# A change to a kernel

A Trainium2 kernel in raw Bass. Each change is traced through the code before it is run; then its result is given, and at the end why.

## The inputs

From the reference program:

~~~python
D_MODEL = 1024
BATCH = 1
SEQ = 512
DEPTH = 2
GRID_W = 64
CTX_LEN = 256
N_MIXERS = 3
N_MOD = 9
D_FF = 2816
EPS = 1e-6
N_FOURIER_GROUPS = 4
D_CONV = D_MODEL
CONV_K = 31
N_HEADS = 16
HEAD_DIM = D_MODEL // N_HEADS
WIN_R = 8
WIN_C = 16
Q_BLOCK_C = 16
K_BAND_C = 32
N_COL_BLOCKS = GRID_W // Q_BLOCK_C
NEG_INF = -1e30
N_LAYERS_A = len(range(0, DEPTH, N_MIXERS))
N_LAYERS_B = len(range(1, DEPTH, N_MIXERS))
N_LAYERS_C = len(range(2, DEPTH, N_MIXERS))
kernel_name = "hybrid_fnet_conformer_natten_prefix_dit"
_drawn_inputs = setup_inputs
def setup_inputs(seed: int = 0) -> dict:
    key = jax.random.key(seed)
    ks = jax.random.split(key, 24)
    D = D_MODEL
    def nrm(k, shape, s):
        return jax.random.normal(k, shape, jnp.float32) * s
    return {
        "x": nrm(ks[0], (BATCH, SEQ, D), 1.0),
        "c": nrm(ks[1], (BATCH, D), 1.0),
        "ctx": nrm(ks[2], (BATCH, CTX_LEN, D), 1.0),
        "c_ctx": nrm(ks[3], (D,), 1.0),
        "w_mod": nrm(ks[4], (DEPTH, D, N_MOD * D), 0.5 * D ** -0.5),
        "b_mod": nrm(ks[5], (DEPTH, N_MOD * D), 0.02),
        "w_ff_in": nrm(ks[6], (DEPTH, 2, D, 2 * D_FF), D ** -0.5),
        "w_ff_out": nrm(ks[7], (DEPTH, 2, D_FF, D), D_FF ** -0.5),
        "fnet_w_out": nrm(ks[8], (N_LAYERS_A, D, D), D ** -0.5),
        "fnet_b_out": nrm(ks[9], (N_LAYERS_A, D), 0.02),
        "conv_w_in": nrm(ks[10], (N_LAYERS_B, D, 2 * D_CONV), D ** -0.5),
        "conv_b_in": nrm(ks[11], (N_LAYERS_B, 2 * D_CONV), 0.02),
        "conv_w_dw": nrm(ks[12], (N_LAYERS_B, CONV_K, D_CONV), CONV_K ** -0.5),
        "conv_b_dw": nrm(ks[13], (N_LAYERS_B, D_CONV), 0.02),
        "conv_ln_g": 1.0 + nrm(ks[14], (N_LAYERS_B, D_CONV), 0.02),
        "conv_ln_b": nrm(ks[15], (N_LAYERS_B, D_CONV), 0.02),
        "conv_w_out": nrm(ks[16], (N_LAYERS_B, D_CONV, D), D_CONV ** -0.5),
        "conv_b_out": nrm(ks[17], (N_LAYERS_B, D), 0.02),
        "na_w_qkv": nrm(ks[18], (N_LAYERS_C, D, 3 * D), D ** -0.5),
        "na_q_gain": 1.0 + nrm(ks[19], (N_LAYERS_C, HEAD_DIM), 0.02),
        "na_k_gain": 1.0 + nrm(ks[20], (N_LAYERS_C, HEAD_DIM), 0.02),
        "na_rpb": nrm(ks[21], (N_LAYERS_C, N_HEADS, 2 * WIN_R - 1, 2 * WIN_C - 1), 0.1),
        "na_w_o": nrm(ks[22], (N_LAYERS_C, D, D), D ** -0.5),
    }
def setup_inputs(seed=0):
    import zlib
    import numpy as np
    out = dict(_drawn_inputs(seed))
    spreads = {}
    factors = {'fnet_b_out': 8.0,
     'conv_b_in': 8.0,
     'conv_b_dw': 8.0,
     'conv_ln_g': 8.0,
     'conv_ln_b': 8.0,
     'conv_b_out': 8.0}
    for name, (base, spread) in spreads.items():
        noise = np.random.default_rng([zlib.crc32(name.encode()), seed]).standard_normal(out[name].shape)
        drawn = base * np.exp(spread * noise) if base else spread * noise
        out[name] = __import__('jax').numpy.asarray(drawn.astype(out[name].dtype))
    for name, factor in factors.items():
        out[name] = (out[name] * factor).astype(out[name].dtype)
    return out
~~~

## The kernel

This version passes the check below. Parts that the changes do not touch are left out, as marked.

~~~python
from contextlib import ExitStack
import numpy as np
import concourse.bass as bass
from concourse import mybir
F32 = mybir.dt.float32
F32R = mybir.dt.float32r
ALU = mybir.AluOpType
ACT = mybir.ActivationFunctionType
P = 128
EPS = 1e-6
N_GROUPS = 4
def hybrid_backbone(nc, x, c, w_mod, b_mod, w_ff_in, w_ff_out, fnet_w_out, fnet_b_out, conv_w_in,
                    conv_b_in, conv_w_dw, conv_b_dw, conv_ln_g, conv_ln_b, conv_w_out, conv_b_out,
                    dft_pair, dft_tail, out):
    T = x.shape[1]
    D = x.shape[2]
    KD = D // P
    TC = T // P
    FF = w_ff_out.shape[2]
    NI = FF // (2 * P)
    TAPS = conv_w_dw.shape[1]
    HALO = TAPS // 2
    NV = 9
    MU = 512
    UC = MU // P
    NMU = NV * D // MU
    GW = D // N_GROUPS
    assert T == 512 and D == 1024 and FF == NI * 2 * P and NI % 2 == 1 and GW == 2 * P
    HEAD = 4
    ROWS = 2 * NMU
    HEAD_ROW = ROWS - HEAD
    FF_UNIT0 = [HEAD, HEAD + NI + 1, HEAD + 2 * (NI + 1), None]
    UNIT_STEPS = [NI - 1, NI - 1, 2 * NMU - FF_UNIT0[2] - 2]
    LOOP_STEPS = [4, 4, 2, 4]
    assert NI == 11 and UNIT_STEPS[2] == 6
# ... lines 36 to 39 left out
    POOL_TAPS = [list(range(e, e + p)) for e, p in SPLIT]
    DVE_TAPS = [list(range(e + p, TAPS)) for e, p in SPLIT]
    assert sum(e - NE for e, _ in SPLIT) <= 13
    def before(ch, taps, less=0):
# ... lines 44 to 46 left out
    FF_PHASE = [FFA, FFB, FFC, FFD]
# ... lines 48 to 55 left out
    for ph, f in ((FFA, 0), (FNET, None), (FFB, 1), (FFC, 2), (CONV, None), (FFD, 3)):
        nxt = ph + 1
        if f is not None:
# ... lines 59 to 74 left out
    PAIR = {FFA: 0, FNET: NI, FFB: NI + 3, FFC: 2 * NI + 3, CONV: 3 * NI + 3, FFD: 3 * NI + 9}
    TAIL = {FFA: 0, FNET: NI, FFB: NI + 1, FFC: 2 * NI + 1, FFD: 3 * NI + 1}
    HB = {"x": 0, FFA: KD}
# ... lines 78 to 84 left out
    NORM_PROJ = {2: FNET, 6: CONV}
    HALF_ADDS = KD - 2
    HT = T // 2
    HALF = [slice(0, HT), slice(HT, T)]
    def last_round_h(f):
        return HB[FF_PHASE[f]] + KD * (NI - 1)
    def h_ready(n, hf, o):
        if n in NORM_FF:
            return last_round_h(NORM_FF[n]) + KD * hf + o + 1
        first = HB[NORM_PROJ[n]]
        return first + o + 1 if o < KD - 2 else first + KD - 2 + 2 * hf + (o - KD + 2) + 1
    MOD_CALLS = [(0, 2, 0), (2, 4, HEAD), (4, NI + 3, HEAD + 2), (NI + 3, NI + 5, NI + 5),
                 (NI + 5, 2 * NI + 4, NI + 7), (2 * NI + 4, 2 * NMU - 2, 2 * NI + 6)]
    MOD_T_BANK = [0, 6, 0, 6, 0, 0]
    GATE_MOD = [3, 5, 6, 7]
# ... lines 100 to 102 left out
    OUT_ORDER = [(2 * hf + t, half) for hf in range(2) for half in range(2) for t in range(2)]
    OUT_BY_ACT = [0, 1, 2, 3, 5, 7]
    ctx = ExitStack()
    with ctx:
        def sb(name, shape, dt=F32):
            return ctx.enter_context(nc.sbuf_tensor(name, shape, dt))
        def sem(name):
            return ctx.enter_context(nc.semaphore(name))
        h = sb("h", [P, KD, T])
        a_hi = sb("a_hi", [P, KD, T], F32R)
        a_lo = sb("a_lo", [P, KD, T], F32R)
        p_hi = sb("p_hi", [P, 2, 2, T], F32R)
        p_lo = sb("p_lo", [P, 2, 2, T], F32R)
# ... lines 116 to 119 left out
        raw_mod = sb("raw_mod", [P, 2, 4, MU])
        mod_acc = sb("mod_acc", [P, MU])
        mod_acc_hi = sb("mod_acc_hi", [P, MU], F32R)
        mod_acc_lo = sb("mod_acc_lo", [P, MU], F32R)
        tmp_a = sb("tmp_a", [P, 2, T])
        tmp_b = sb("tmp_b", [P, 2, T])
        tmp_c = sb("tmp_c", [P, 2, T])
        sq_sum = sb("sq_sum", [P, T])
        u_pad = sb("u_pad", [P, 3, T + 2 * HALO])
# ... lines 129 to 139 left out
        silu_c = sb("silu_c", [P, KD])
# ... lines 141 to 146 left out
        vec_rows = tmp_c[0:64, 1, 0:P]
        bmod_rows = tmp_c[0:NV * KD, 0, 0:2 * P].rearrange("k (l p) -> k l p", l=2)
        wdw_rows = raw_down[0:TAPS, 0:KD]
        y_conv = raw_mod[:].rearrange("p a b n -> p (a b) n")
        y_hi = p_hi[:].rearrange("p a b n -> p (a b) n")
        y_lo = p_lo[:].rearrange("p a b n -> p (a b) n")
        extra_taps = [tmp_b[:].rearrange("p a n -> p (a n)")[:, m * P:(m + 1) * P] for m in range(8)]
        extra_taps += [mod_acc[:, m * P:(m + 1) * P] for m in range(4)] + [tap_last[:]]
        pool_acc = tmp_c
        pool_term = raw_down[:].rearrange("p a n -> p (a n)").rearrange("p (s n) -> p s n", s=TERMS)
        diag = tmp_b[:, 0].rearrange("p (t n) -> p t n", t=TC)
        x_rows = raw_mod[:].rearrange("p a b n -> p (a b n)").rearrange("p (t d) -> p t d", t=TC)
        out_rows = [raw_pair[s][:].rearrange("p a b n -> p (a b n)").rearrange("p (t d) -> p t d", t=TC)
                    for s in range(2)]
        slot_rows = [raw_pair[s][:].rearrange("p a b n -> p (a b n)").rearrange("p (k n) -> p k n", k=KD)
                     for s in range(2)]
        head_rows = [slot_rows[1], slot_rows[1], slot_rows[0], raw_mod[:].rearrange("p a b n -> p (a b) n")]
        C_COL, B_IN, B_DW, LN_G, LN_B, B_OUT, B_FNET = 0, 8, 24, 32, 40, 48, 56
        ps = [ctx.enter_context(nc.psum_tensor(f"bank{b}", [P, 512], F32)) for b in range(8)]
        TOK_BANK, RSTD_BANK, MEAN_BANK, MOD_BANK, Y_SUM_BANK = 4, 5, 6, 7, 7
        HEAD_BANK = {2: 2, 3: 3}
        HALF_BANK = {1: (3, 5), 2: (4, 5), 3: (3, 5), 4: (3, 5), 6: (4, 5)}
        def tok_bank(n, hf):
            return ps[HALF_BANK[n][hf]][:, 0:2]
        def half_tmp(k):
# ... lines 172 to 177 stand in the diff
        s_x_in = sem("x_loaded")
        s_head_in = [sem(f"head_half_loaded{n}") for n in range(2 * HEAD)]
        s_pair_in = [sem(f"pair_loaded{s}") for s in range(2)]
        s_down_in = sem("down_loaded")
        s_mod_in = [sem(f"mod_half_loaded{n}") for n in range(2)]
        s_out = sem("out_stored")
        s_const = sem("constants_ready")
        s_c_t = sem("c_transposed")
        s_vec_t = sem("vec_transposed")
        s_vec = sem("vec_ready")
        s_silu_c = sem("silu_c_ready")
        s_take = sem("chunk_for_h_ready")
        s_h = sem("h_chunk_updated")
# ... lines 191 to 196 stand in the diff
        s_mod_split = sem("mod_split_ready")
        s_mod_sum = sem("mod_summed")
        s_mod_row = sem("mod_rows_updated")
        s_mod_t = sem("mod_transposed")
        s_mod = sem("mod_ready")
        s_gate = sem("gate_ready")
        s_gu = sem("gate_up_ready")
        s_silu = sem("silu_ready")
        s_prod = sem("product_ready")
        s_p_hi = sem("p_hi_ready")
        s_p = sem("p_ready")
        s_center = sem("centered_ready")
        s_sq = sem("square_ready")
        s_sq_sum = sem("squares_added")
        s_tok = sem("token_sums")
        s_std = sem("token_std")
        s_rstd = sem("token_rstd")
        s_diag = sem("diag_ready")
        s_rb = sem("rstd_broadcast")
        s_t = sem("normed_ready")
        s_a_hi = sem("a_hi_ready")
        s_a_full = sem("a_full_ready")
        s_a = sem("a_ready")
        s_half_sq = [sem(f"half_square_ready{hf}") for hf in range(2)]
        s_half_add = [sem(f"half_squares_added{hf}") for hf in range(2)]
# ... lines 222 to 263 left out
        def _(sp):
# ... lines 265 to 283 left out
            def mod_unit(layer, col):
                v = w_mod[layer].rearrange("(k p) n -> p k n", p=P)
                return [v[:, 4 * half:4 * half + 4, bass.ds(col, MU)] for half in range(2)]
            def mod_loads(unit, layer, col):
                for half, src in enumerate(mod_unit(layer, col)):
                    sp.wait_ge(s_mod_mac, unit * 8 - 24 + 4 * (half + 1))
                    sp.dma_start(raw_mod[:, half], src).then_inc(s_mod_in[half], 16)
            for t in range(TC):
                sp.dma_start(x_rows[:, t], x[0, t * P:(t + 1) * P, :]).then_inc(s_x_in, 16)
            def head_load(unit):
                for half, src in enumerate(mod_unit(0, unit * MU)):
                    sp.dma_start(head_rows[unit][:, 4 * half:4 * half + 4], src).then_inc(
                        s_head_in[2 * unit + half], 16)
# ... lines 297 to 300 left out
            sp.wait_ge(s_mod_mac, KD)
# ... lines 302 to 305 left out
            for half, src in enumerate(mod_unit(0, HEAD * MU)):
                sp.dma_start(raw_mod[:, half], src).then_inc(s_mod_in[half], 16)
            sp.wait_ge(s_mod_mac, 2 * KD)
# ... lines 309 to 311 left out
            def ff_step(f, i, unit, layer, col, load_up):
                if load_up is not None:
# ... lines 314 to 322 left out
                if unit is not None:
                    mod_loads(unit, layer, col)
            def feed_forward(f, next_pairs):
                first = PAIR[FF_PHASE[f]]
                u0 = FF_UNIT0[f]
                if u0 is not None:
                    layer, j0 = layer_unit(u0 + 1)
                    ff_step(f, 0, u0 + 1, layer, j0 * MU, lambda: ff_pair(f, 2, first + 2))
                    layer, j0 = layer_unit(u0 + 2)
                    mod_loads(u0 + 2, layer, j0 * MU)
                    layer, j0 = layer_unit(u0 + 3)
                else:
                    ff_step(f, 0, None, 0, 0, lambda: ff_pair(f, 2, first + 2))
                def step(i, odd, with_unit):
                    load_up = lambda: ff_pair(f, i + 2, first + 3 + odd)
                    if with_unit:
                        ff_step(f, i, i + (u0 + 2), layer, i * MU + (j0 - 1) * MU, load_up)
                    else:
                        ff_step(f, i, None, 0, 0, load_up)
                with sp.Fori(0, LOOP_STEPS[f]) as r:
                    for odd in range(2):
                        step(r * 2 + (1 + odd), odd, f < 3)
                for i in range(1 + 2 * LOOP_STEPS[f], NI - 2):
                    step(i, (i - 1) % 2, i < UNIT_STEPS[f])
                for n, i in enumerate((NI - 2, NI - 1)):
                    load_up = next_pairs[n] if next_pairs else None
                    if f < 2:
                        unit = u0 + 2 + i
# ... lines 351 to 381 left out
            for n, (t, half) in enumerate(OUT_ORDER):
                sp.wait_ge(s_out_row, n + 1)
                sp.dma_start(out[0, t * P:(t + 1) * P, half * 512:(half + 1) * 512],
                             out_rows[0][:, t, half * 512:(half + 1) * 512]).then_inc(s_out, 16)
            sp.wait_ge(s_out, 16 * 2 * TC)
        @block.gpsimd
        def _(pool):
            pool.memset(ident[:], 0.0).then_inc(s_const, 1)
            pool.memset(ones[:], 1.0).then_inc(s_const, 1)
            pool.memset(mean_w[:], 1.0 / D).then_inc(s_const, 1)
            pool.memset(eps_col[:], EPS).then_inc(s_const, 1)
            pool.memset(u_pad[:], 0.0).then_inc(s_const, 1)
            pool.memset(ones_r[:].bitcast(F32), 1.0).then_inc(s_const, 1)
            pool.memset(mod_rows[:], 0.0).then_inc(s_const, 1)
            pool.wait_ge(s_const, 7)
            pool.affine_select(out=ident[:], in_=ident[:], compare_op=ALU.not_equal, fill=1.0, base=0,
                               pattern=[[-1, P]], channel_multiplier=1).then_inc(s_const, 1)
            def square_add(n, hf, o):
                hs, r = HALF[hf], HN.index(n)
                pool.wait_ge(s_half_sq[hf], KD * r + o + 1)
                if o == 1:
                    pool.tensor_tensor(sq_sum[:, hs], tmp_a[:, 0, hs], tmp_a[:, 1, hs],
                                       ALU.add).then_inc(s_half_add[hf], 1)
                else:
                    pool.wait_ge(s_half_add[hf], HALF_ADDS * r + o - 1)
                    pool.tensor_tensor(sq_sum[:, hs], sq_sum[:, hs], tmp_a[:, o % 2, hs],
                                       ALU.add).then_inc(s_half_add[hf], 1)
            def ff_square_adds(n):
                for hf in range(2):
                    for o in range(1, KD - 1):
                        square_add(n, hf, o)
            def project_square_adds(n):
                for o in range(1, KD - 2):
                    for hf in range(2):
# ... lines 416 to 424 stand in the diff
                acc = pool_acc[:, ch % 2]
                for j in range(len(POOL_TAPS[ch]) - 1):
                    term = before(ch, POOL_TAPS) + j + 1
                    pool.wait_ge(s_term, term + 1)
                    if j == 0:
                        if ch >= 2:
                            pool.wait_ge(s_tap, before(ch - 2, DVE_TAPS) + 2)
                        pool.tensor_tensor(acc, pool_term[:, (term - 1) % TERMS], pool_term[:, term % TERMS],
                                           ALU.add).then_inc(s_pool_tap, 1)
                    else:
                        pool.wait_ge(s_pool_tap, adds)
                        pool.tensor_tensor(acc, acc, pool_term[:, term % TERMS], ALU.add).then_inc(s_pool_tap, 1)
                    adds += 1
            project_square_adds(6)
        @block.scalar
        def _(act):
            def pair_hi(unit, pair, j):
                b = unit[0]
                act.wait_ge(s_pair_in[pair % 2], 32 * (pair // 2 + 1))
                act.activation(w_hi[b][:], raw_pair[pair % 2][:, :, j, :], ACT.Copy).then_inc(s_w_hi[b], 1)
            def down_hi(b, loads):
                act.wait_ge(s_down_in, loads)
                act.activation(w_hi[b][:], raw_down[:], ACT.Copy).then_inc(s_w_hi[b], 1)
            def mod_hi(unit, sum_before=False):
                act.wait_ge(s_mod_mac, unit * 8 + 8)
                if sum_before:
                    act.wait_ge(s_mod_sum, unit)
                act.activation(mod_acc_hi[:], mod_acc[:], ACT.Copy).then_inc(s_mod_hi, 1)
# ... lines 453 to 498 left out
            def ff_norm(n, layer, v, next_hi_unit, among=None):
# ... lines 500 to 512 left out
                if among is None:
# ... lines 514 to 550 left out
            def gated(f, i, ch, par):
                silu(f, i, ch)
                product_hi(f, i, ch, par)
# ... lines 554 to 556 left out
            def product_hi(f, i, ch, par):
                act.wait_ge(s_prod, i * 2 + (2 * NI * f + ch + 1))
                act.activation(p_hi[:, par, ch], tmp_b[:, ch], ACT.Copy).then_inc(s_p_hi, 1)
            def next_hi(f, i, ch, par):
                pair = PAIR[FF_PHASE[f]] + par + 1
                act.wait_ge(s_pair_in[pair % 2], (i - par) * 16 + 32 * (pair // 2 + 1))
                b = UP[f][ch][0]
                act.activation(w_hi[b][:], raw_pair[pair % 2][:, :, ch, :], ACT.Copy).then_inc(s_w_hi[b], 1)
            def ff_step(f, i, par, unit, last_step, next_unit):
# ... lines 566 to 569 left out
                if unit is not None and sum_first:
                    mod_hi(unit, sum_before=True)
                gated(f, i, 0, par)
                if last_step:
                    down_hi(DOWN_LAST[f][0], 16 * (TAIL[FF_PHASE[f]] + NI))
                else:
                    next_hi(f, i, 0, par)
                if unit is not None and not sum_first:
                    mod_hi(unit)
                gated(f, i, 1, par)
                if not last_step:
                    next_hi(f, i, 1, par)
                elif next_unit is not None:
                    pair_hi(next_unit[0], next_unit[1], 0)
            def feed_forward(f, next_unit):
                u0 = FF_UNIT0[f]
# ... lines 586 to 588 left out
                if u0 is not None:
                    mod_hi(u0 - 2)
# ... lines 591 to 593 left out
                if u0 is not None:
                    mod_hi(u0 - 1, sum_before=True)
                def step(i, par, with_unit):
                    ff_step(f, i, par, i + (u0 - 1) if with_unit else None, isinstance(i, int) and i == NI - 1,
                            next_unit)
                step(1, 1, f < 3)
                with act.Fori(0, LOOP_STEPS[f]) as r:
                    for odd in range(2):
                        step(r * 2 + (2 + odd), odd, f < 3)
                for i in range(2 + 2 * LOOP_STEPS[f], NI):
                    step(i, i % 2, f < 3 and i <= UNIT_STEPS[f])
# ... lines 605 to 612 left out
            act.activation(silu_c[:], ps[MOD_BANK][:, C_COL:C_COL + KD], ACT.Silu).then_inc(s_silu_c, 1)
# ... lines 614 to 616 left out
            act.wait_ge(s_mod, 2)
# ... lines 618 to 661 left out
            for ch in range(KD):
# ... lines 663 to 669 left out
                for j, tap in enumerate(POOL_TAPS[ch]):
                    term = before(ch, POOL_TAPS) + j
                    if term >= TERMS:
                        old = term - TERMS
                        c0 = max(k for k in range(ch + 1) if before(k, POOL_TAPS) <= old)
                        act.wait_ge(s_pool_tap, before(c0, POOL_TAPS, 1) + max(old - before(c0, POOL_TAPS), 1))
                    act.activation(pool_term[:, term % TERMS], u_pad[:, ch % 3, tap:tap + T], ACT.Identity,
# ... lines 677 to 694 left out
            for n, (t, half) in enumerate(OUT_ORDER):
                if n in OUT_BY_ACT:
# ... lines 697 to 699 left out
                    act.activation(out_rows[0][:, t, half * 512:(half + 1) * 512],
                                   ps[n % 4][:], ACT.Copy).then_inc(s_out_row, 1)
        @block.vector
        def _(dve):
            def pair_lo(unit, pair, j):
                b, use = unit
                dve.wait_ge(s_w_hi[b], use + 1)
                dve.tensor_tensor(w_lo[b][:], raw_pair[pair % 2][:, :, j, :], w_hi[b][:].bitcast(F32),
                                  ALU.subtract).then_inc(s_w[b], 1)
            def down_lo(unit):
                b, use = unit
                dve.wait_ge(s_w_hi[b], use + 1)
                dve.tensor_tensor(w_lo[b][:], raw_down[:], w_hi[b][:].bitcast(F32),
                                  ALU.subtract).then_inc(s_w[b], 1)
            def mod_mac(unit, half_ready, rows):
                for k in range(KD):
                    if k % 4 == 0:
                        half_ready(k // 4)
                    if k == 0:
                        if isinstance(unit, int) and unit > 0:
                            dve.wait_ge(s_mod_split, unit)
                        dve.tensor_scalar(mod_acc[:], rows(k), silu_c[:, 0:1], None,
                                          ALU.mult).then_inc(s_mod_mac, 1)
                    else:
                        dve.wait_ge(s_mod_mac, unit * 8 + k)
                        dve.scalar_tensor_tensor(out=mod_acc[:], in0=rows(k), scalar=silu_c[:, k:k + 1],
                                                 in1=mod_acc[:], op0=ALU.mult,
                                                 op1=ALU.add).then_inc(s_mod_mac, 1)
            def mod_lo(unit):
# ... lines 729 to 740 stand in the diff
                    dve.wait_ge(s_mod_row, unit)
                dve.scalar_tensor_tensor(out=mod_rows[:], in0=ps[MOD_BANK][0:ROWS, :],
                                         scalar=ident[0:ROWS, bass.ds(unit, 1)], in1=mod_rows[:],
                                         op0=ALU.mult, op1=ALU.add).then_inc(s_mod_row, 1)
            def mod_columns(call):
                dve.wait_ge(s_mod_t, call + 1)
                row_range_columns(call, *MOD_CALLS[call])
                if call == 0:
                    row_range_columns(call, ROWS - 2, ROWS, 2)
            def row_range_columns(call, row0, row1, unit0):
                n = row1 - row0
                cols = [v[:].rearrange("p l n -> p (l n)")[:, unit0 * UC:(unit0 + n) * UC].rearrange(
# ... lines 753 to 760 stand in the diff
                q = n // 5
                dve.wait_ge(s_sq, KD * q + o + 1)
                if o == 1:
                    dve.tensor_tensor(sq_sum[:], tmp_a[:, 0], tmp_a[:, 1], ALU.add).then_inc(s_sq_sum, 1)
                else:
                    dve.wait_ge(s_sq_sum, ADDS * q + o - 1)
                    dve.tensor_tensor(sq_sum[:], sq_sum[:], tmp_a[:, o % 2], ALU.add).then_inc(s_sq_sum, 1)
            def token_rstd(n):
                q = n // 5
                dve.wait_ge(s_std, q + 1)
                dve.reciprocal(tok_rstd[:], tok_std[:]).then_inc(s_rstd, 1)
                dve.wait_ge(s_rstd, q + 1)
                for t in range(TC):
                    dve.tensor_scalar(diag[:, t], ident[:], tok_rstd[:, t:t + 1], None,
                                      ALU.mult).then_inc(s_diag, 1)
            def normed(n, src, after=()):
                q = n // 5
                def lo(k):
                    dve.wait_ge(s_a_full, KD * q + k + 1)
                    dve.tensor_tensor(a_lo[:, k], tmp_c[:, k % 2], a_hi[:, k].bitcast(F32),
                                      ALU.subtract).then_inc(s_a, 1)
                    for at, work in after:
                        if at == k:
                            work()
                dve.wait_ge(s_rb, q + 1)
                for k in range(KD):
                    if k >= 2:
                        dve.wait_ge(s_a_full, KD * q + k - 1)
                    dve.tensor_tensor(tmp_b[:, k % 2], src[:, k], ps[RSTD_BANK][:], ALU.mult).then_inc(s_t, 1)
# ... lines 790 to 792 left out
            def half_rstd(n, hf):
# ... lines 794 to 798 left out
                for t in range(2 * hf, 2 * hf + 2):
                    dve.tensor_scalar(diag[:, t], ident[:], tok_rstd[:, t:t + 1], None,
                                      ALU.mult).then_inc(s_half_diag[hf], 1)
            def half_normed(n, hf, k, layer, v):
                hs, r = HALF[hf], HN.index(n)
                if k == 0:
                    dve.wait_ge(s_half_rb[hf], r + 1)
                    dve.wait_ge(s_mod, NORM_MOD[r])
# ... lines 807 to 811 left out
                dve.scalar_tensor_tensor(out=half_tmp(k)[:, hs], in0=h[:, k, hs],
                                         scalar=mod[:, layer, (v + 1) * KD + k:(v + 1) * KD + k + 1],
                                         in1=sq_sum[:, hs] if copied else rstd_bank(n, hf), op0=ALU.mult, op1=ALU.mult).then_inc(s_half_t[hf], 1)
            def half_lo(n, hf, k, layer, v):
                hs = HALF[hf]
                dve.wait_ge(s_half_hi[hf], KD * HN.index(n) + k + 1)
                dve.scalar_tensor_tensor(out=a_lo[:, k, hs], in0=half_tmp(k)[:, hs],
                                         scalar=mod[:, layer, v * KD + k:v * KD + k + 1],
                                         in1=a_hi[:, k, hs].bitcast(F32), op0=ALU.add,
                                         op1=ALU.subtract).then_inc(s_half_a[hf], 1)
# ... lines 822 to 827 left out
            def ff_norm(n, layer, v, call, next_lo_unit, among=None):
# ... lines 829 to 844 left out
                if among is None:
# ... lines 846 to 859 left out
                among()
                half_chunks(n, 0, range(6, 8), layer, v)
                half_chunks(n, 1, range(6, 8), layer, v)
            def gated(f, i, ch, par):
                gate_product(f, i, ch)
                product_lo(f, i, ch, par)
            def gate_product(f, i, ch):
                dve.wait_ge(s_silu, i * 2 + (2 * NI * f + ch + 1))
                dve.tensor_tensor(tmp_b[:, ch], tmp_a[:, ch], ps[2 * ch + 1][:], ALU.mult).then_inc(s_prod, 1)
            def product_lo(f, i, ch, par):
                dve.wait_ge(s_p_hi, i * 2 + (2 * NI * f + ch + 1))
                dve.tensor_tensor(p_lo[:, par, ch], tmp_b[:, ch], p_hi[:, par, ch].bitcast(F32),
                                  ALU.subtract).then_inc(s_p, 1)
            def flush(f, done, d):
                dve.wait_ge(s_take, done * KD + (HB[FF_PHASE[f]] + d + 1))
                dve.scalar_tensor_tensor(out=h[:, d], in0=ps[4 + d % 4][:], scalar=half_gate[:, f, d:d + 1],
                                         in1=h[:, d], op0=ALU.mult, op1=ALU.add).then_inc(s_h, 1)
            def flush_half(f, hf, d):
                hs = HALF[hf]
                dve.wait_ge(s_take, last_round_h(f) + KD * hf + d + 1)
                dve.scalar_tensor_tensor(out=h[:, d, hs], in0=ps[4 + d % 4][:, hs], scalar=half_gate[:, f, d:d + 1],
                                         in1=h[:, d, hs], op0=ALU.mult, op1=ALU.add).then_inc(s_h, 1)
            def next_lo(f, i, ch, par):
                b, use = UP[f][ch]
                pair_lo((b, i + (use + 1)), PAIR[FF_PHASE[f]] + par + 1, ch)
            def ff_step(f, i, par, unit, last_step, next_unit, after_down):
# ... lines 886 to 902 stand in the diff
                for d in range(KD):
                    flush(f, i - 1, d)
                if not last_step:
                    next_lo(f, i, 1, par)
                elif next_unit is not None:
# ... lines 908 to 927 stand in the diff
                    if f < 2:
                        mod_columns(1 + 2 * f)
                    la, v = f // 2, 2 if f % 2 == 0 else 8
                    dve.wait_ge(s_mod, GATE_MOD[f])
                    dve.tensor_scalar(half_gate[:, f], mod[:, la, v * KD:(v + 1) * KD], 0.5, None,
                                      ALU.mult).then_inc(s_gate, 1)
                    dve.wait_ge(s_gate, f + 1)
                def step(i, par, with_unit, after_down=None):
                    ff_step(f, i, par, i + (u0 - 1) if with_unit else None, isinstance(i, int) and i == NI - 1,
                            next_unit, after_down)
                step(1, 1, f < 3, gate_columns)
                with dve.Fori(0, LOOP_STEPS[f]) as r:
                    for odd in range(2):
                        step(r * 2 + (2 + odd), odd, f < 3)
                for i in range(2 + 2 * LOOP_STEPS[f], NI):
                    step(i, i % 2, f < 3 and i <= UNIT_STEPS[f])
            def project(n, layer, v, after, first_lo_unit):
                ph = NORM_PROJ[n]
                def update(e):
                    o, hf = PROJ[e]
                    d, hs = WO_ORDER[o], slice(0, T) if hf is None else HALF[hf]
                    dve.wait_ge(s_take, HB[ph] + e + 1)
                    dve.scalar_tensor_tensor(out=h[:, d, hs], in0=ps[o % 4][:, hs],
                                             scalar=mod[:, layer, 5 * KD + d:5 * KD + d + 1], in1=h[:, d, hs],
                                             op0=ALU.mult, op1=ALU.add).then_inc(s_h, 1)
                for o in range(KD - 2):
# ... lines 954 to 973 left out
            def add_mixer_bias(layer, col):
                dve.wait_ge(s_mod, (4, 7)[layer])
                dve.tensor_tensor(mix_bias[:, layer], mod[:, layer, 5 * KD:6 * KD], vecs[:, col:col + KD],
                                  ALU.mult).then_inc(s_bias, 1)
                dve.wait_ge(s_bias, (KD + 1) * layer + 1)
                for d in range(KD):
                    dve.tensor_scalar(h[:, d], h[:, d], mix_bias[:, layer, d:d + 1], None,
                                      ALU.add).then_inc(s_bias, 1)
# ... lines 982 to 988 left out
            def head_mac(unit):
                def ready(half):
                    dve.wait_ge(s_head_in[2 * unit + half], 16)
                mod_mac(unit, ready, lambda k: head_rows[unit][:, k])
            def head_row(unit):
# ... lines 994 to 998 left out
                dve.scalar_tensor_tensor(out=mod_rows[:], in0=ps[HEAD_BANK[unit]][0:ROWS, :],
                                         scalar=ident[0:ROWS, HEAD_ROW + unit:HEAD_ROW + unit + 1],
                                         in1=mod_rows[:], op0=ALU.mult, op1=ALU.add).then_inc(s_head_row, 1)
# ... lines 1002 to 1004 left out
            mod_lo(0)
# ... lines 1006 to 1009 left out
            mod_lo(1)
# ... lines 1011 to 1018 left out
            for v in range(NV):
                dve.tensor_scalar(bmv[:, :, v], bm[:, :, v], 1.0 if v % 3 == 1 else 0.0, None,
                                  ALU.add).then_inc(s_vec, 1)
# ... lines 1022 to 1028 left out
            def spectrum_lo(g):
                for t in range(TC):
                    dve.wait_ge(s_y_hi, TC * g + t + 1)
                    dve.tensor_tensor(y_lo[:, t], ps[t][:], y_hi[:, t].bitcast(F32), ALU.subtract).then_inc(s_y, 1)
# ... lines 1033 to 1035 left out
            for g in range(N_GROUPS):
                if g + 1 < N_GROUPS:
                    spectrum_lo(g + 1)
                for cc in range(2):
                    dve.wait_ge(s_f_hi, 2 * g + cc + 1)
                    dve.tensor_tensor(a_lo[:, 2 * g + cc], ps[SEQ_BANKS[g][cc]][:], a_hi[:, 2 * g + cc].bitcast(F32),
                                      ALU.subtract).then_inc(s_f, 1)
# ... lines 1043 to 1055 left out
            for ch in range(KD + 1):
                if ch < KD:
# ... lines 1058 to 1060 left out
                    dve.scalar_tensor_tensor(out=u_pad[:, ch % 3, HALO:HALO + T], in0=ps[2 * (ch % 2)][:],
                                             scalar=vecs[:, B_IN + ch:B_IN + ch + 1], in1=tmp_a[:, ch % 2],
                                             op0=ALU.add, op1=ALU.mult).then_inc(s_u, 1)
# ... lines 1064 to 1073 left out
                for j, tap in enumerate(DVE_TAPS[c1]):
                    src, w = u_pad[:, c1 % 3, tap:tap + T], wdw[:, c1, tap:tap + 1]
                    if j == 0 and apart:
                        dve.tensor_scalar(even, src, w, None, ALU.mult).then_inc(s_tap, 1)
# ... lines 1078 to 1088 left out
                    dve.scalar_tensor_tensor(out=dst, in0=src, scalar=w, in1=acc, op0=ALU.mult,
                                             op1=ALU.add).then_inc(s_tap, 1)
                dve.wait_ge(s_tap, taps + n_taps)
                if apart:
                    dve.tensor_tensor(y_conv[:, c1], y_conv[:, c1], even, ALU.add).then_inc(s_merge, 1)
                    dve.wait_ge(s_merge, c1 + 1)
                    dve.wait_ge(s_pe_tap, c1 + 1)
                dve.tensor_tensor(y_conv[:, c1], y_conv[:, c1], bank, ALU.add).then_inc(s_merge, 1)
                if c1 >= 1:
# ... lines 1098 to 1100 left out
                    dve.tensor_tensor(sq_sum[:] if apart else ps[Y_SUM_BANK][:],
                                      y_conv[:, 0] if c1 == 1 else ps[Y_SUM_BANK][:], y_conv[:, c1],
                                      ALU.add).then_inc(s_y_sum, 1)
# ... lines 1104 to 1106 left out
            for d in range(KD):
                dve.tensor_tensor(y_conv[:, d], y_conv[:, d], ps[MEAN_BANK][:],
                                  ALU.subtract).then_inc(s_center, 1)
# ... lines 1110 to 1122 left out
            for n, (t, half) in enumerate(OUT_ORDER):
                if n not in OUT_BY_ACT:
                    dve.wait_ge(s_out_t, n + 1)
                    dve.wait_ge(s_out_row, n)
                    dve.tensor_copy(out_rows[0][:, t, half * 512:(half + 1) * 512],
                                    ps[n % 4][:]).then_inc(s_out_row, 1)
        @block.tensor
        def _(pe):
# ... lines 1131 to 1134 left out
            def mod_sum(unit):
                pe.wait_ge(s_mod_split, unit + 1)
                pe.matmul(ps[MOD_BANK][0:ROWS, :], ones_r[:], mod_acc_hi[:], start=True, stop=False,
                          skip_group_check=True)
                pe.matmul(ps[MOD_BANK][0:ROWS, :], ones_r[:], mod_acc_lo[:], start=False, stop=True,
                          skip_group_check=True).then_inc(s_mod_sum, 1)
# ... lines 1141 to 1147 left out
            def head_sum(unit):
                for half in range(2):
                    pe.wait_ge(s_head_in[2 * unit + half], 16)
                    for k in range(4 * half, 4 * half + 4):
                        ins = pe.matmul(ps[HEAD_BANK[unit]][0:ROWS, :], silu_c[:, k:k + 1].to_broadcast([P, ROWS]),
# ... lines 1153 to 1205 left out
            def first_two(units, n, done):
                for hf in range(2):
                    for ch, (b, use) in enumerate(units):
                        if hf == 0:
                            pe.wait_ge(s_w[b], use + 1)
                        ins = in_half(b, 2 * ch, n, hf, ch == 0)
                        if hf == 1:
                            ins.then_inc(done, 1)
            def in_chunk(b, banks, waits_a, done):
                for k in range(KD):
                    if waits_a:
                        pe.wait_ge(s_a_hi, k + 1)
                    for s in range(2):
                        tile_hi, tile_lo = w_hi[b][:, s * KD + k], w_lo[b][:, s * KD + k]
                        pe.matmul(ps[banks + s][:], tile_hi, a_hi[:, k], start=k == 0, stop=False,
                                  skip_group_check=True)
                        pe.matmul(ps[banks + s][:], tile_lo, a_hi[:, k], start=False, stop=False,
                                  skip_group_check=True)
                    if waits_a:
                        pe.wait_ge(s_a, k + 1)
                    for s in range(2):
                        ins = pe.matmul(ps[banks + s][:], w_hi[b][:, s * KD + k], a_lo[:, k], start=False,
                                        stop=k == KD - 1, skip_group_check=True)
                ins.then_inc(done, 1)
            def up(f, i, ch, waits_a):
                b, use = UP[f][ch]
                pe.wait_ge(s_w[b], i + (use + 1))
                if not (isinstance(i, int) and i == 0):
                    pe.wait_ge(s_prod, i * 2 + (2 * NI * f + ch - 1))
                in_chunk(b, 2 * ch, waits_a, s_gu)
            def down(f, done, par, unit):
                b = DOWN[f][0]
                pe.wait_ge(s_w[b], done + (DOWN[f][1] + 1))
                pe.wait_ge(s_p, done * 2 + (2 * NI * f + 2))
                for d in range(KD):
                    if d >= 4:
                        pe.wait_ge(s_h, done * KD + (HB[FF_PHASE[f]] + d - 3))
                    else:
                        pe.wait_ge(s_h, done * KD + (HB[FF_PHASE[f]] + d - 3))
                    if d == 3 and unit is not None:
                        pe.wait_ge(s_mod_row, unit + 1)
                    for j in range(2):
                        ins = product(ps[4 + d % 4][:], w_hi[b][:, j * KD + d], w_lo[b][:, j * KD + d],
                                      p_hi[:, par, j], p_lo[:, par, j], j == 0, j == 1)
                    ins.then_inc(s_take, 1)
            def feed_forward(f, n):
                u0 = FF_UNIT0[f]
                if f == 0:
                    up(f, 0, 0, True)
                    up(f, 0, 1, False)
                else:
                    first_two(UP[f], n, s_gu)
                if u0 is not None:
                    pe.wait_ge(s_mod_row, u0 - 2)
                    mod_sum(u0 - 2)
                def step(i, par, with_unit, late_unit=False):
                    up(f, i, 0, False)
                    if late_unit:
                        pe.wait_ge(s_mod_row, u0 - 1)
                        mod_sum(u0 - 1)
                        if f < 2:
                            mod_transpose(1 + 2 * f)
                    up(f, i, 1, False)
                    unit = None
                    if with_unit:
                        unit = i + (u0 - 1)
                        if late_unit:
                            pe.wait_ge(s_mod_row, u0)
                        else:
                            pe.wait_ge(s_h, i * KD + (HB[FF_PHASE[f]] - KD))
                        mod_sum(unit)
                    down(f, i - 1, 1 - par, unit)
                step(1, 1, f < 3, late_unit=f < 3)
                with pe.Fori(0, LOOP_STEPS[f]) as r:
                    for odd in range(2):
                        step(r * 2 + (2 + odd), odd, f < 3)
                for i in range(2 + 2 * LOOP_STEPS[f], NI):
                    step(i, i % 2, f < 3 and i <= UNIT_STEPS[f])
                b, use = DOWN_LAST[f]
                pe.wait_ge(s_w[b], use + 1)
                pe.wait_ge(s_p, 2 * NI * (f + 1))
            def last_down(f, hf, ds):
                hs, b = HALF[hf], DOWN_LAST[f][0]
                for d in ds:
                    pe.wait_ge(s_h, last_round_h(f) + KD * hf + d - 3)
                    for j in range(2):
                        ins = product(ps[4 + d % 4][:, hs], w_hi[b][:, j * KD + d], w_lo[b][:, j * KD + d],
                                      p_hi[:, 0, j, hs], p_lo[:, 0, j, hs], j == 0, j == 1)
                    ins.then_inc(s_take, 1)
            def last_round(f, n):
                last_down(f, 0, range(4))
                mod_transpose(2 if f == 0 else 3 + f)
                last_down(f, 0, range(4, KD))
                last_down(f, 1, range(4))
                half_sums(n, 0)
                last_down(f, 1, range(4, 6))
                half_spread(n, 0)
                last_down(f, 1, range(6, KD))
            def project(uses, order_waits, n):
                first = HB[NORM_PROJ[n]]
                for e, (o, hf) in enumerate(PROJ):
                    b, use = uses[o // 2]
                    hs, dd = slice(0, T) if hf is None else HALF[hf], o % 2
                    if dd == 0 and hf != 1:
                        pe.wait_ge(s_w[b], use + 1)
                    if o >= 4:
                        pe.wait_ge(s_h, first + (o - 3 if hf != 1 else e - 1))
# ... lines 1313 to 1401 left out
            def conv_taps(ch):
# ... lines 1403 to 1406 left out
                for j, tap in enumerate(PE_TAPS[ch]):
                    pe.wait_ge(s_diag_tap, before(ch, PE_TAPS) + j + 1)
                    ins = pe.matmul(ps[4 + ch % 2][:], tap_matrix(ch, j), u_pad[:, ch % 3, tap:tap + T],
# ... lines 1410 to 1428 left out
            def out_transpose(n):
                t, half = OUT_ORDER[n]
                pe.wait_ge(s_h, last_round_h(3) + KD * (n // 4) + 4 * half + 4)
                if n >= 4:
                    pe.wait_ge(s_out_row, n - 3)
                for j in range(4):
                    ins = pe.transpose(ps[n % 4][:, j * P:(j + 1) * P], h[:, 4 * half + j, t * P:(t + 1) * P], ident[:])
# ... lines 1436 to 1443 left out
def dft_tables(T, D):
# ... lines 1445 to 1448 left out
    ks = np.arange(T)
    ang = 2 * np.pi * ((ks[:, None] * ks[None, :]) % T) / T
    seq = np.concatenate([np.cos(ang), -np.sin(ang)], axis=1) / np.sqrt(T)
    unit0 = np.zeros((P, 16, P))
    unit0[:, :8] = chan.reshape(2, P, 4, P).transpose(1, 0, 2, 3).reshape(P, 8, P)
    rows = seq.reshape(T // P, P, 2 * T).transpose(1, 0, 2)
# ... lines 1455 to 1478 left out
~~~

## The check

Each version is built for the chip and then run in the instruction-level simulator with its race detector on. The run must end, and the outputs must be finite and agree with the reference within bounds. A version can fail by a data race, a semaphore race, a deadlock, NaN or inf, wrong values, a read of memory that it has not written, or a refusal by the build. The simulator fills memory that was never written with NaN and refuses most reads of bytes that still belong to an earlier tile.

## Change 1, to the kernel above

~~~diff
--- before.py
+++ after.py
@@ -172,6 +172,7 @@
             return (tmp_b if k % 4 < 2 else tmp_c)[:, k % 2]
         def rstd_bank(n, hf):
             return ps[HALF_BANK[n][hf]][:, HT:T]
+        mod_term = u_pad[:, 0:2, HALO:HALO + T]
         SEQ_BANKS = [(4, 6)] * (N_GROUPS - 1) + [(1, 2)]
         s_c_in = sem("c_loaded")
         s_vec_in = sem("vec_loaded")
@@ -191,6 +192,7 @@
         s_w_hi = [sem(f"w_hi_ready{b}") for b in range(3)]
         s_w = [sem(f"w_ready{b}") for b in range(3)]
         s_mod_mac = sem("mod_accumulated")
+        s_mod_term = sem("mod_term_ready")
         s_head_sum = sem("head_summed")
         s_head_row = sem("head_rows_updated")
         s_mod_hi = sem("mod_hi_ready")
@@ -416,9 +418,40 @@
                         square_add(n, hf, o)
                 for hf in range(2):
                     square_add(n, hf, KD - 2)
+            def mod_unit(unit):
+                loads = unit * 16 + 16 * (3 - HEAD)
+                def term(j):
+                    if j % 4 == 0:
+                        pool.wait_ge(s_mod_in[j // 4], loads)
+                    if j >= 3:
+                        pool.wait_ge(s_mod_mac, unit * 8 + j - 1)
+                    pool.tensor_scalar(mod_term[:, j % 2], raw_mod[:, j // 4, j % 4], silu_c[:, j:j + 1], None,
+                                       ALU.mult).then_inc(s_mod_term, 1)
+                pool.wait_ge(s_mod_in[0], loads)
+                pool.wait_ge(s_mod_split, unit)
+                pool.tensor_scalar(mod_acc[:], raw_mod[:, 0, 0], silu_c[:, 0:1], None,
+                                   ALU.mult).then_inc(s_mod_mac, 1)
+                term(1)
+                for j in range(1, KD):
+                    if j + 1 < KD:
+                        term(j + 1)
+                    pool.wait_ge(s_mod_term, unit * 7 + j - 14)
+                    pool.wait_ge(s_mod_mac, unit * 8 + j)
+                    pool.tensor_tensor(mod_acc[:], mod_acc[:], mod_term[:, j % 2], ALU.add).then_inc(s_mod_mac, 1)
+                pool.wait_ge(s_mod_hi, unit + 1)
+                pool.wait_ge(s_mod_sum, unit)
+                pool.tensor_tensor(mod_acc_lo[:], mod_acc[:], mod_acc_hi[:].bitcast(F32),
+                                   ALU.subtract).then_inc(s_mod_split, 1)
+            def ff_units(f):
+                first = FF_UNIT0[f] - 2
+                with pool.Fori(0, UNIT_STEPS[f] + 2) as r:
+                    mod_unit(r + first)
+            ff_units(0)
             ff_square_adds(1)
             project_square_adds(2)
+            ff_units(1)
             ff_square_adds(3)
+            ff_units(2)
             ff_square_adds(4)
             adds = 0
             for ch in range(KD):
@@ -729,12 +762,6 @@
                 dve.wait_ge(s_mod_hi, unit + 1)
                 dve.tensor_tensor(mod_acc_lo[:], mod_acc[:], mod_acc_hi[:].bitcast(F32),
                                   ALU.subtract).then_inc(s_mod_split, 1)
-            def mod_half_ready(loads):
-                def ready(half):
-                    dve.wait_ge(s_mod_in[half], loads)
-                return ready
-            def ring_rows(k):
-                return raw_mod[:, k // 4, k % 4]
             def mod_row(unit):
                 dve.wait_ge(s_mod_sum, unit + 1)
                 if not isinstance(unit, int) or unit > 0:
@@ -753,8 +780,6 @@
                     "p (u c) -> p c u", c=UC) for v in (mod, bmod)]
                 src = ps[MOD_T_BANK[call]][:, 0:UC * ROWS].rearrange("p (c u) -> p c u", c=UC)[:, :, row0:row1]
                 dve.tensor_tensor(cols[0], src, cols[1], ALU.add).then_inc(s_mod, 1)
-            def ring_mac(unit):
-                mod_mac(unit - 2, mod_half_ready(16 * (unit - HEAD + 1)), ring_rows)
             def square_add(n, o):
                 if o == 0:
                     return
@@ -886,17 +911,11 @@
                 down_lo((DOWN[f][0], i + (DOWN[f][1] - 1)))
                 if after_down is not None:
                     after_down()
-                if unit is not None:
-                    mod_mac(unit, mod_half_ready(i * 16 + 16 * (FF_UNIT0[f] - HEAD + 2)), ring_rows)
-                if unit is not None and after_down is not None:
-                    mod_lo(unit)
                 gated(f, i, 0, par)
                 if last_step:
                     down_lo(DOWN_LAST[f])
                 else:
                     next_lo(f, i, 0, par)
-                if unit is not None and after_down is None:
-                    mod_lo(unit)
                 gated(f, i, 1, par)
                 if unit is not None:
                     mod_row(unit)
@@ -908,20 +927,13 @@
                     pair_lo(next_unit[0], next_unit[1], 0)
             def feed_forward(f, next_unit):
                 u0 = FF_UNIT0[f]
-                if u0 is not None:
-                    ring_mac(u0)
                 gate_product(f, 0, 0)
                 next_lo(f, 0, 0, 0)
-                if u0 is not None:
-                    mod_lo(u0 - 2)
                 product_lo(f, 0, 0, 0)
-                if u0 is not None:
-                    mod_mac(u0 - 1, mod_half_ready(16 * (u0 + 2 - HEAD)), ring_rows)
                 gated(f, 0, 1, 0)
                 next_lo(f, 0, 1, 0)
                 if u0 is not None:
                     mod_row(u0 - 2)
-                    mod_lo(u0 - 1)
                 def gate_columns():
                     if u0 is not None:
                         mod_row(u0 - 1)
~~~

### Trace

1. Hunks in order.
 - `mod_term` names `u_pad[:, 0:2, HALO:HALO + T]`, a two-slot scratch.
 - New semaphore `s_mod_term`.
 - Pool gains `mod_unit`, touching `raw_mod`, `silu_c`, `mod_acc`, `mod_term`, `mod_acc_hi` and `mod_acc_lo`. It gains `ff_units(0/1/2)` among its square adds.
 - DVE loses `mod_half_ready`, `ring_rows` and `ring_mac`.
 - DVE `ff_step` loses `mod_mac` and `mod_lo`; DVE `feed_forward` loses `ring_mac`, `mod_lo(u0-2)`, `mod_mac(u0-1)` and `mod_lo(u0-1)`. `mod_row` stays.

2. Unit coverage. NMU = 18, ROWS = 36, `FF_UNIT0` = 4, 16, 28, and `UNIT_STEPS` = 10, 10, 6. Pool trips: f=0 starts at 2 for 12 trips (2..13); f=1 starts at 14 for 12 (14..25); f=2 starts at 26 for 8 (26..33). The old DVE code did u0-2, u0-1, then i+u0-1 for i=1..10 (1..6 for f=2), the same units. DVE keeps units 0 and 1.

3. Load counts. `loads = unit * 16 + 16 * (3 - HEAD)` gives 16 for unit 2. The old `ring_mac(4)` waited for 16*(4-4+1) = 16. Unit 4 gives 48; the old step 1 gave 16+16*2 = 48. Unit 33 gives 512; the old i=6 gave 96+16*26 = 512. Equal.

4. Can a load overwrite rows still being read? sp waits `s_mod_mac >= unit*8-24+4*(half+1)`. For ring unit 5 these are 20 and 24. Unit 2 on Pool counts 17 (product), 18, 19, 20 (adds of terms 1, 2, 3). Each add waits for its term's `s_mod_term`, so at 20 every read of half 0 has finished, and at 24 every read of half 1. Term 4 has its own wait on `s_mod_in[1]`. Closed by `pool.wait_ge(s_mod_term, unit * 7 + j - 14)`.

5. Term counting. Unit 2, j=1 waits 1; j=7 waits 7; unit 3, j=1 waits 8; unit 33, j=7 waits 224 = 32*7. These are exact. The adds wait `unit*8+j`: 17 for unit 2, j=1, which is the initial product. The Trainium skill (GPSIMD engine reference) warns that consecutive Pool instructions are no barrier between its cores; here each read-after-write has a wait anyway.

6. Slot reuse. Term 3 rewrites slot 1 and waits `s_mod_mac >= unit*8+2`, which is the add of term 1. Term 7 waits unit*8+6, the add of term 5. Do terms 1 and 2 of the next unit wait for adds 7 and 6 of the last? `pool.wait_ge(s_mod_split, unit)` needs the previous subtraction, which waited `s_mod_hi`, which ACT raised after mac unit*8+8. The same chain protects `mod_acc` against ACT's read of it.

7. Handover from DVE. Pool's first increment of `s_mod_mac` follows `s_mod_split >= 2`, raised by DVE `mod_lo(1)`. Thus 16 is reached by DVE before Pool adds 17, and no increment of the two engines floats. `silu_c` was read by DVE behind its own wait, and the split passes that order on. `mod_acc` was last read by DVE in `mod_lo(1)`.

8. `mod_acc_lo`: Pool waits `s_mod_sum >= unit`, so PE has finished with unit-1. For unit 2 it waits 2, the sum of unit 1.

9. `mod_acc_hi`: ACT's plain `mod_hi(unit)` waits only for the mac count. Formerly DVE issued that mac after `mod_row(unit-1)`, which waited for `s_mod_sum`. Pool's mac has no such wait, so can ACT overwrite `mod_acc_hi` while PE reads it? In the plain branch ACT runs `gated(f, i, 0, par)` first, whose `product_hi` waits `s_prod` for (i,0). DVE issues that product after step i-1's `mod_row(unit-1)` and its `dve.wait_ge(s_mod_sum, unit + 1)` at the older unit. That orders the PE read ahead of the copy. The other branch has `sum_before=True`.

10. The plain `mod_hi(u0 - 2)` at phase start. For f=0, unit 1's sum precedes `mod_row(1)` and the columns behind `act.wait_ge(s_mod, 2)`. For f=1 and f=2, DVE's last-step `mod_row` precedes every flush of the last round, and those flushes feed the norm that ACT takes part in. Closed.

11. PE bank 7. `mod_sum` previously also learned DVE's position from `s_mod_split`. In a loop step PE waits `s_h >= i*KD + HB - KD`: i=2 gives HB+8, all flushes of round 0, including d=3 and 7. At i=1 it waits `s_mod_row >= u0`. For the first sum of f=1, `first_two` has consumed activations that DVE split after its last bank-7 flushes. In `down`, d=3 still waits `s_mod_row >= unit+1`.

12. ACT writes of `w_hi` and `tmp_a` after a lost DVE order. `next_hi(f,i,0)` follows the `s_prod` wait, and DVE's product is behind `down_lo` and the preceding `pair_lo`. ACT's next silu follows `product_hi` of the same channel. Ordered without the mac wait. ACT lines 566 to 569, 586 to 588 and 591 to 593 are left out and are not guessed at.

13. Deadlock trial for f=0. Unit 2: ring 4 is loaded, Pool macs reach 24, ACT `mod_hi(2)`, Pool split 3, PE sum 3, DVE row 3. Unit 3: ACT waits sum 3, Pool split 4; PE waits row 3 after `up(1,0)`, sums unit 3, and DVE `gate_columns` takes it. Unit 4: ACT waits sum 4, Pool split 5, PE sum behind row 4. Unit 8 follows the same pattern inside the loop. Unit 13 at i=10: its ring 15 load comes at sp i=9. Pool then reaches `ff_square_adds(1)`, wanted only after that round. Ring 16 waits macs 108 and 112, which unit 13 supplies without needing a later phase. No cycle.

14. `u_pad` lifetime. Pool's memset finishes before `wait_ge(s_const, 7)`. The slots cover columns 15..526 of 542, so the zero halos survive. In CONV, DVE rewrites the interior of rows 0 and 1. Is Pool finished? `mod_row(33)` waits sum 34, PE waited split 34, and that split follows adds 1..7 of unit 33. The printed aliases put nothing else there. `raw_mod` and `mod_acc` reuse in CONV follows the same chain.

15. Legality. Pool touches no PSUM here: `raw_mod`, `silu_c`, `mod_acc` and `mod_term` are all SBUF. Pool already runs fp32 `tensor_tensor`; `tensor_scalar` with a [P,1] scalar is new on it, and the Trainium skill does not say it is refused. No printed use of the deleted helpers remains. Separate multiply and add of eight fp32 terms alters at most rounding.

16. Weighing. The riskiest access is ACT's write of `mod_acc_hi` without a direct sum wait, closed by `act.wait_ge(s_prod, i * 2 + (2 * NI * f + ch + 1))` standing behind DVE's `mod_row`. The counts match at first, middle and last units. The remaining risk is in unprinted lines and in Pool's `tensor_scalar`. The forecast is a pass.

Verdict before the run: it passes the check (chance of passing: 84 in 100).

### Result

The version failed with a data race.

~~~text
PsumBankConflict: PSUM bank conflict (core 0): PE WRITE(bank6) and the earlier DVE READ(bank6) both use PSUM bank 6, partitions 0-31, and nothing orders them: the earlier instruction is DVE instruction #83 and engine PE is only synchronized with DVE instructions through #82.
Prior Instruction I-3036 : DVE TensorTensor wait:S[mod_transposed]>=2 out=[dt.float32@mod_set+16:[[144, 128], [1, 4], [4, 2]]] in=[dt.float32@bank6_set+2:[[512, 128], [36, 4], [1, 2]], dt.float32@bmod_set+16:[[144, 128], [1, 4], [4, 2]]] op=AluOpType.add  update:S[mod_ready]++1
Current Instruction I-5379 :  PE Matmult wait:S[h_chunk_updated]>=7 out=[dt.float32@bank6_set:[[512, 128], [1, 512]]] in=[dt.float32r@p_hi_set:[[2048, 128], [1, 512]], dt.float32r@w_hi2_set+256:[[2048, 128], [1, 128]]] start_tensor_calc=True stop_tensor_calc=False tile_size=(128, 128) tile_position=(0, 0) 
~~~

## Trying a fix

The DVE read I-3036 waits `mod_transposed>=2`: it is `mod_columns(1)` in `gate_columns`, reading bank 6 (`MOD_T_BANK[1]`). The PE write I-5379 waits `h_chunk_updated>=7`: it is `down(0, 0, ...)` at d = 2, since 0 + 8 + 2 - 3 = 7. `pe.wait_ge(s_mod_row, u0)` covers only `mod_row(u0 - 1)`, the instruction just before that read. Formerly `mod_sum(u0)` waited on a split that DVE raised in `mod_lo(unit)` after `gate_columns`. The deleted `mod_lo(unit)` in `ff_step` carried that order; Pool now raises the split independently. PE needs a wait on the read's own increment, `s_mod`: 3 for f=0. For f=1, `mod_columns(3)` also reads bank 6 and needs 5. Both counts are `GATE_MOD[f]`. A wait beside the row wait mends both phases and leaves the arithmetic on Pool.

~~~diff
--- before.py
+++ after.py
@@ -1284,4 +1284,6 @@
                         if late_unit:
                             pe.wait_ge(s_mod_row, u0)
+                            if f < 2:
+                                pe.wait_ge(s_mod, GATE_MOD[f])
                         else:
                             pe.wait_ge(s_h, i * KD + (HB[FF_PHASE[f]] - KD))
~~~

Call 0 raises `s_mod` twice and each later call once, so 3 and 5 mark the ends of calls 1 and 3. PE has issued the needed transpose before this wait, and DVE reaches the columns without the later sum, so no cycle forms. For f=2 there is no column read at this point. The bank-7 and `w_hi` orders seem covered by `s_mod_row`, `s_h` and `s_prod`. A second lost order in unprinted lines remains the main risk. Chance of passing: 82 in 100.

The patched version passed the check.

The run confirms that the bank 6 pair is ordered for both calls, and no second fault showed; the patched version was not run on a chip. The patch cures the fault with the mod work still on Pool. It gives up overlap of the column read with `mod_sum(u0)` and the first two groups of `down`, an order that the passing kernel also had. "PE needs a wait on the read's own increment" is too strict: `s_gate >= f + 1` also follows the read.

## Why change 1 failed

The rule is that a wait on a compute instruction's increment orders only what comes before the counted increment: the raising engine's earlier compute instructions, and what that engine had itself waited for. A count that another engine now raises covers the first one's reads only where a chain of waits leads from them to the increment. Before the change `mod_lo(unit)` stood behind `after_down()` on DVE, so PE's wait in `mod_sum(unit)` protected the bank. The Trainium skill (PSUM page) gives the bank rule: a TensorE write and a VectorE read on one bank and quadrant at the same time collide, so on a chip the run can end with an error and the read can return wrong data. PE could also overwrite the columns unread.

The trace in hindsight. Step 11 went wrong. It noted that "`mod_sum` previously also learned DVE's position from `s_mod_split`", then tested only bank 7. The lost wait covered everything that DVE had issued before `mod_lo(unit)`, including what `after_down()` reads.

The printed code showed it: `MOD_T_BANK = [0, 6, 0, 6, 0, 0]`, `mod_columns(1 + 2 * f)` in `gate_columns`, and `ps[4 + d % 4]` in `down`. The step's own fact that i=1 waits `s_mod_row >= u0` stops just before the column read. The failing run did not get as far as the same gap in feed-forward 1; the patched version ran through it with its wait in place.

Step 13 walked the same moment, but only for deadlock. Step 16 named `mod_acc_hi` as the riskiest access and never weighed the PSUM banks of the transposes. The recounted load, mac and term numbers in steps 3 to 6 hold.

To carry over. When a semaphore's increments move from one engine to another, list every earlier read and write of the old engine that its waiters relied on, in SBUF as well as in each PSUM bank, and find another chain of waits that follows each of them.
